# A change to a kernel

A Trainium2 kernel in raw Bass. Each change is traced through the code before it is run; then its result is given, and at the end why.

## The inputs

From the reference program:

~~~python
D_MODEL = 1024
BATCH = 1
SEQ = 512
DEPTH = 2
NORM_EPS = 1e-6
D_FF = 2816
D_MIX = D_MODEL
MLA_HEADS = 8
MLA_NOPE_DIM = 64
MLA_ROPE_DIM = 32
MLA_V_DIM = 64
MLA_QK_DIM = MLA_NOPE_DIM + MLA_ROPE_DIM
MLA_Q_RANK = 256
MLA_KV_RANK = 128
MLA_WIDTH = MLA_HEADS * MLA_V_DIM
ROPE_THETA = 10000.0
Q_BLOCK = 128
CONV_WIDTH = D_MIX // 4
CONV_KERNEL = 31
HY_WIDTH = D_MIX - MLA_WIDTH - CONV_WIDTH
HY_ORDER = 2
HY_SHORT_KERNEL = 3
HY_EMB_DIM = 33
HY_FILTER_DIM = 64
HY_FAST_DECAY_PCT = 0.3
HY_SLOW_DECAY_PCT = 1.5
HY_DECAY_TARGET = 1e-2
HY_FILTER_OUT = HY_ORDER * 2 * HY_WIDTH
IN_MLA_Q = MLA_Q_RANK
IN_MLA_KV = MLA_KV_RANK
IN_MLA_KPE = MLA_ROPE_DIM
IN_CONV = 2 * CONV_WIDTH
IN_HY = (HY_ORDER + 1) * HY_WIDTH
OFF_Q = 0
OFF_KV = OFF_Q + IN_MLA_Q
OFF_KPE = OFF_KV + IN_MLA_KV
OFF_CONV = OFF_KPE + IN_MLA_KPE
OFF_HY = OFF_CONV + IN_CONV
IN_COLS = OFF_HY + IN_HY
DEPTH_2 = 1
MEM_LEN = 256
HEAD_DIM = 64
NSA_HEADS = 16
NSA_KV_GROUPS = 4
CMP_LEN = 32
CMP_STRIDE = 16
def setup_inputs(seed=0):
    out = dict(first_inputs(seed))
    for name, value in second_inputs(seed + 1).items():
        if name != "x":
            out[name + "_2"] = value
    return out
def setup_inputs(seed=0):
    import zlib
    import numpy as np
    out = dict(_drawn_inputs(seed))
    spreads = {}
    factors = {'conv_ln_b': 2.895,
     'hy_filt_freq': 5.54,
     'g_mix_2': 3.128,
     'cmp_pos_k_2': 64.0,
     'cmp_pos_v_2': 64.0,
     'b_rg_a_2': 33.855,
     'b_rg_i_2': 8.0,
     'g_mem_2': 8.0,
     'g_mlp_2': 10.204,
     'g_final_2': 8.065,
     'conv_b_2': 3.632}
    for name, (base, spread) in spreads.items():
        noise = np.random.default_rng([zlib.crc32(name.encode()), seed]).standard_normal(out[name].shape)
        drawn = base * np.exp(spread * noise) if base else spread * noise
        out[name] = __import__('jax').numpy.asarray(drawn.astype(out[name].dtype))
    for name, factor in factors.items():
        out[name] = (out[name] * factor).astype(out[name].dtype)
    return out
~~~

## The kernel

This version passes the check below. Parts that the changes do not touch are left out, as marked.

~~~python
import itertools
import math
from contextlib import ExitStack
import numpy as np
import concourse.bass as bass
from concourse import mybir
F32 = mybir.dt.float32
F32R = mybir.dt.float32r
I32 = mybir.dt.int32
ALU = mybir.AluOpType
ACT = mybir.ActivationFunctionType
AX = mybir.AxisListType
P = 128
# ... lines 14 to 16 left out
KC = D // P
F = 2816
PARTS = (12, 10)
DEPTH = 2
EPS = 1e-6
HEADS, NOPE, ROPE, VDIM = 8, 64, 32, 64
# ... lines 23 to 32 left out
NCMP = (T - 32) // 16 + 1
CPAD = 32
# ... lines 35 to 42 left out
RING = 4
SPLIT = 2
PIECES = 4
SLOT = 12 * P
# ... lines 47 to 56 left out
def column_places():
    at, places = 0, {}
    for layer in range(DEPTH):
# ... lines 60 to 66 left out
def stream():
# ... lines 68 to 73 left out
        for part in parts:
            add(8, per * part)
            add(part, 8)
    for _ in range(DEPTH):
# ... lines 78 to 86 left out
    for name, count in BLOCKS2:
        at[name] = first[8]
        first[8] += count
# ... lines 90 to 100 left out
    before = FIRST[s - 1] if s else 0
# ... lines 102 to 104 left out
class Walk:
    def __init__(self):
        self.n = self.m = self.aux = self.sq = self.norm = self.full = self.split = 0
# ... lines 108 to 116 left out
    def bank(self):
        self.m += 1
        return self.m - 1
def at_turn(base, per, i):
    return base if i is None else i * per + base
def build(nc, d):
# ... lines 123 to 125 left out
    with ctx:
# ... lines 127 to 129 left out
        K1 = 1024
        KB2 = T * 4
        X_AT, U_AT, RING_AT = 0, 16 * K1, 48 * K1
        H_AT = 96 * K1
        TMP_AT = 144 * K1
# ... lines 135 to 139 left out
        w_raw = [place(f"w_raw{i}", [P, SLOT], F32, RING_AT + i * SLOT * 4) for i in range(RING)]
        w_hi = [place(f"w_hi{i}", [P, SLOT], F32R, RING_AT + (4 + i) * SLOT * 4) for i in range(SPLIT)]
        w_lo = [place(f"w_lo{i}", [P, SLOT], F32R, RING_AT + (6 + i) * SLOT * 4) for i in range(SPLIT)]
        h_hi = place("h_hi", [P, 12, T], F32R, H_AT)
        h_lo = place("h_lo", [P, 12, T], F32R, H_AT + 24 * K1)
        sq = [place(f"sq{i}", [P, T], F32, TMP_AT + i * KB2) for i in range(2)]
        std = place("std", [P, T], F32, TMP_AT + 2 * KB2)
        rinv = place("rinv", [P, T], F32, TMP_AT + 3 * KB2)
        full = [place(f"full{i}", [P, T], F32, TMP_AT + (4 + i) * KB2) for i in range(3)]
# ... lines 149 to 155 left out
        ones = place("ones", [P, P], F32, at + 512)
        rot = place("rot", [P, P], F32, at + 1024)
        mx, nb, sums, e0, ri = (place(name, [P, 8, 8], F32, at + 1536 + 256 * k)
                                for k, name in enumerate(("mx", "nb", "sums", "e0", "ri")))
        weighed, inverse = mx[:, 0, :], nb[:, 0, :]
        mxc, sumc, ric, floors = (place(name, [P, 8], F32, at + 1536 + 5 * 256 + 32 * k)
                                  for k, name in enumerate(("mxc", "sumc", "ric", "floors")))
        assert at + 1536 + 5 * 256 + 4 * 32 <= 175 * K1
        R_AT = 175 * K1
        def mid(name, shape, at, dt=F32):
            return place(name, shape, dt, at)
        hm_q = mid("hm_q", [P, 4, T], H_AT)
        a_in = mid("a_in", [P, 2, T], R_AT + 8 * K1)
        g_sig = mid("g_sig", [P, 2, T], R_AT + 12 * K1)
        y_mla = mid("y_mla", [P, 4, T], R_AT + 8 * K1)
# ... lines 171 to 174 left out
        f_w4 = mid("f_w4", [HYF, 1024], R_AT)
        decay = [mid(f"decay{i}", [P, T], R_AT + (4 + 10 * i) * K1) for i in range(2)]
        f_h = [mid(f"f_h{i}", [HYF, T], R_AT + (6 + 2 * i) * K1) for i in range(2)]
        f_n = mid("f_n", [P, T], R_AT + 10 * K1)
        f_a = mid("f_a", [P, T], R_AT + 12 * K1)
        f_sum = mid("f_sum", [P, 2, 2, HYC], R_AT + 8 * K1)
        f_front = mid("f_front", [P, 2, HYC], R_AT + 12 * K1)
        f_z = mid("f_z", [EMB, T], R_AT + 16 * K1)
        f_w1 = mid("f_w1", [EMB, HYF], R_AT + 18 * K1)
        f_w23 = mid("f_w23", [HYF, 2, HYF], R_AT + 18 * K1 + 256)
        fsum = mid("fsum", [P, TB, 2, HYC], R_AT + 16 * K1)
        fdif = mid("fdif", [P, TB, 2, HYC], R_AT + 24 * K1)
        dft = mid("dft", [P, 2, 2, 2, T // 2], R_AT)
        spec = mid("spec", [P, 2, 2, 2, 2, HYC], R_AT + 16 * K1)
# ... lines 189 to 195 left out
        y_spec = mid("y_spec", [P, 2, 2, 2, HYC], H_AT + 40 * K1)
        odds1 = [odds[0], mid("odds_last", [P, T], R_AT + 14 * K1)]
        v_tok1 = mid("v_tok1", [P, TB, HYC], U_AT + 28 * K1)
        v_pm1 = mid("v_pm1", [P, 2, 2, HYC], U_AT + 16 * K1)
        prod1 = mid("prod1", [P, 2, 2, HYC], U_AT + 20 * K1)
        y_spec1 = mid("y_spec1", [P, 2, 2, 2, HYC], U_AT + 24 * K1)
        y_pm1 = hy[:, 0:2, :].rearrange("p s (h c) -> p s h c", h=2)
        HYENA = ((odds, v_tok, v_pm, prod, y_pm, y_spec), (odds1, v_tok1, v_pm1, prod1, y_pm1, y_spec1))
        qn, kvn = hm_q[:, 0:2, :], hm_q[:, 2:3, :]
        q_all = mid("q_all", [P, HEADS, T], H_AT + 16 * K1)
        k_all = mid("k_all", [P, HEADS, T], H_AT + 32 * K1)
        v_all = mid("v_all", [P, TB, T], U_AT)
# ... lines 208 to 213 stand in the diff
        w_ra = mid("w_ra", [P, 2, KC, P], H_AT)
        xc = [mid(f"xc{i}", [P, T], H_AT + (8 + 2 * i) * K1) for i in range(2)]
        kx = mid("kx", [P, 2, MEM], H_AT + 12 * K1)
        vx = mid("vx", [P, 2, MEM], H_AT + 14 * K1)
        rs, sqt, gm1, rw, ra, rh = (mid(name, [P, T], H_AT + (16 + 2 * i) * K1)
                                    for i, name in enumerate(("rs", "sqt", "gm1", "rw", "ra", "rh")))
        lamt = mid("lamt", [P, 8, KC], H_AT + 28 * K1)
        mem_t = mid("mem_t", [P, KC, MEM], R_AT + 20 * K1)
        mem_sq = mid("mem_sq", [P, KC, MEM], H_AT + 29 * K1)
        mem_hi = mid("mem_hi", [P, KC, MEM], H_AT + 29 * K1, F32R)
        mem_lo = mid("mem_lo", [P, KC, MEM], H_AT + 37 * K1, F32R)
        qx = mid("qx", [P, 2, T], R_AT + 16 * K1)
        ox = mid("ox", [P, 2, T], R_AT + 28 * K1)
        w_xo = mid("w_xo", [P, 2, D], R_AT + 20 * K1)
# ... lines 228 to 235 left out
        c_blk = mid("c_blk", [P, 16, GROUPS, NCMP], R_AT + 20 * K1)
# ... lines 237 to 264 left out
        w_loaded = [sem(f"w_loaded{i}") for i in range(RING)]
        w_hi_ready = sem("w_hi_ready")
        w_split = sem("w_split")
        gemm_done = sem("gemm_done")
# ... lines 269 to 271 left out
        sq_used = sem("sq_used")
        sum_done = sem("sum_done")
# ... lines 274 to 281 left out
        dve_link = sem("dve_link")
        vec_ready = sem("vec_ready")
# ... lines 284 to 325 left out
        even_taken = sem("even_taken")
# ... lines 327 to 344 left out
        def col(name, layer, k, rows=P):
            c = places[(name, layer) if layer is not None else name] + k
# ... lines 347 to 351 left out
        def wait_taken(eng, m, i=None):
            eng.wait_ge(taken[m % 4], at_turn(m // 4 + 1, 1, i))
        def weights(n, k):
            hi = w_hi[n % SPLIT][:, 0:k * P].rearrange("p (k n) -> p k n", n=P)
            lo = w_lo[n % SPLIT][:, 0:k * P].rearrange("p (k n) -> p k n", n=P)
            return hi, lo
        def mixer_banks(w):
# ... lines 359 to 361 left out
            at["norm q"] = w.bank()
            at["norm kv"] = w.bank()
            at["back", 0] = [w.small() for _ in range(2)]
# ... lines 365 to 367 left out
            at["turned q"] = [w.bank() for _ in range(2)]
            return at
        ORDER = range(TB)
        KEEP = [full[0], full[1], full[2], sg[0]]
# ... lines 372 to 401 left out
        def _(sp):
# ... lines 403 to 406 left out
            for k, first, count in plan:
                src = d[f"w{k}"]
                def load(j, i=None):
                    slot = (n + j) % RING
                    if i is not None or n + j >= RING:
                        sp.wait_ge(w_split, at_turn(n + j - RING + 1, RING, i))
                    index = first + j if i is None else i * RING + (first + j)
                    block_ = src[bass.ds(index, 1)].rearrange("o p f -> (o p) f")
                    sp.dma_start(w_raw[slot][:, 0:k * P], block_).then_inc(w_loaded[slot], 16)
                if count % RING:
                    for j in range(count):
                        load(j)
                else:
                    for j in range(RING):
                        load(j)
                    with sp.Fori(1, count // RING) as i:
                        for j in range(RING):
                            load(j, i)
                n += count
            for c in range(KC):
                sp.wait_ge(out_ready, c + 1)
                sp.dma_start(d["out"][:, c, :], out_t[:, c, :]).then_inc(out_written, 16)
# ... lines 429 to 446 stand in the diff
                    pool.wait_ge(w_hi_ready, at_turn(m + 1, RING, i))
                    size = k * P // PIECES
                    for q in range(PIECES):
# ... lines 450 to 456 stand in the diff
                    for j in range(RING):
                        split(j)
                    with pool.Fori(1, count // RING) as i:
                        for j in range(RING):
                            split(j, i)
                n += count
        @block.tensor
        def _(pe):
            w = Walk()
            def open_bank(m, i=None):
                if i is not None or m >= 4:
                    pe.wait_ge(taken[m % 4], at_turn(m // 4, 1, i))
                return ring[m % 4]
            def multiply(n, out, k, rhs_hi, rhs_lo, i=None, ready=None, order=None):
                pe.wait_ge(w_split, at_turn(n + 1, RING, i))
                hi, lo = weights(n, k)
                for s, c in enumerate(order or range(k)):
                    if ready is not None:
                        ready(s)
                    pe.matmul(out, hi[:, c, :], rhs_hi(c), start=(s == 0), stop=False)
                    pe.matmul(out, hi[:, c, :], rhs_lo(c), start=False, stop=False)
                    mm = pe.matmul(out, lo[:, c, :], rhs_hi(c), start=False, stop=(s == k - 1))
                mm.then_inc(gemm_done, 1)
            def of_u(ready=None):
                n, m = w.gemm()
                multiply(n, open_bank(m)[:, :], KC, lambda c: u_hi[:, c, :], lambda c: u_lo[:, c, :],
                         ready=ready)
            def u_arrives(c):
                pe.wait_ge(u_ready, w.split - KC + c + 1)
            def norm(tiles, size=T, split=True, m=None):
                m = w.bank() if m is None else m
                out = open_bank(m)
                for c in range(tiles):
                    pe.wait_ge(sq_ready, w.sq + 1)
                    pe.matmul(out[:, 0:size], ones[:, :], sq[w.sq % 2][:, 0:size], start=(c == 0),
                              stop=(c == tiles - 1)).then_inc(sq_used, 1)
                    w.sq += 1
                w.full += tiles
                w.norm += 1
                if split:
# ... lines 497 to 513 stand in the diff
                w.n += count
# ... lines 515 to 527 stand in the diff
                    def down(j, i):
                        ready = (lambda c: pe.wait_ge(h_ready, w.hid + c + 1)) if i is None and j == 0 else None
                        multiply(w.n + j, open_bank(w.m + j, i)[:, :], part, lambda c: h_hi[:, c, :],
                                 lambda c: h_lo[:, c, :], i, ready)
                    looped(8, down)
                    w.hid += part
                    if steps and p == 0:
                        filter_products(layer, at)
                        at += 1
            def filter_products(layer, at):
                if 1 <= at < 4:
                    l = at - 1
                    if l == 0:
# ... lines 541 to 546 left out
                elif at >= 4:
# ... lines 548 to 614 left out
            def pairs(units):
# ... lines 616 to 626 left out
                for s in range(steps + 2):
# ... lines 628 to 642 left out
                    if now:
                        pe.wait_ge(exp_done, p0 + parts_of(units, 2 * s))
                        pe.wait_ge(rope_done, w.rope)
                        for b in range(2):
                            for e, (u, _) in enumerate(now):
# ... lines 648 to 651 left out
                    def project(gap, gaps):
                        nonlocal at
                        end = FIRST[s] + CHUNKS[s] * (gap + 1) // gaps if s < steps else at
                        for g in range(at, end):
                            b, c = divmod(g, KC)
                            n, m = marks[b]
                            if c == 0:
                                open_beside(b, m)
                                pe.wait_ge(w_split, n + 1)
                            hi, lo = weights(n, KC)
                            bank = beside[b % 2]
                            pe.matmul(bank[:, :], hi[:, c, :], u_hi[:, c, :], start=(c == 0), stop=False,
                                      skip_group_check=True)
                            pe.matmul(bank[:, :], hi[:, c, :], u_lo[:, c, :], start=False, stop=False,
                                      skip_group_check=True)
                            mm = pe.matmul(bank[:, :], lo[:, c, :], u_hi[:, c, :], start=False, stop=(c == KC - 1),
                                           skip_group_check=True)
                            if c == KC - 1:
                                mm.then_inc(gemm_done, 1)
                        at = end
# ... lines 672 to 675 left out
                    project(next(gap), gaps)
                    if first:
# ... lines 678 to 683 left out
                        project(next(gap), gaps)
                        pe.wait_ge(c_taken, last[0][0]["head"] // 2 + 1)
                    for g in range(groups):
# ... lines 687 to 710 left out
                        project(next(gap), gaps)
                    if last:
# ... lines 713 to 719 left out
                        for b in range(2):
                            for c in range(groups):
                                end = b == 1 and c == groups - 1
                                for e, (u, k) in enumerate(last):
# ... lines 724 to 733 left out
            def rope_product(raw, rows, cols_, m_raw, mark=None):
                a, m = w.small() if mark is None else mark
                out = open_bank(m)
                if m_raw is not None:
# ... lines 738 to 741 left out
            def mixer(layer):
                a, m = w.small()
                out = open_bank(m)
                pe.wait_ge(f_total, layer + 1)
                for o in range(2):
                    for c in range(2):
                        mm = pe.matmul(out[:, 2 * o + c:2 * o + c + 1], f_sum[:, 0, o, P * c:P * c + P], ones[:, 0:1],
                                       start=(o == 0 and c == 0), stop=True, skip_group_check=True)
                mm.then_inc(aux_done, 1)
                norm_x()
# ... lines 752 to 754 left out
                def project_in(k):
                    n, m = at["in", k]
                    multiply(n, open_bank(m)[:, :], KC, lambda c: u_hi[:, c, :], lambda c: u_lo[:, c, :],
                             ready=u_arrives if k == 0 else None)
                def turn(o):
# ... lines 760 to 763 left out
                    else:
                        pe.wait_ge(vec_ready, v0 + 4)
# ... lines 766 to 771 left out
                def forward(o, j):
# ... lines 773 to 775 left out
                    elif o == 1:
# ... lines 777 to 785 left out
                def back(o, c, j, out):
# ... lines 787 to 794 left out
                for at_, k in enumerate(W_IN[0:11]):
# ... lines 796 to 804 left out
                f0 = w.full
                norm(2, split=False, m=at["norm q"])
                norm(1, split=False, m=at["norm kv"])
                pe.wait_ge(first_tables_in, 32 * (layer + 1))
                outs = [open_bank(m) for a, m in at["back", 0]]
                for j in range(2):
                    pe.wait_ge(vec_ready, v0 + j + 1)
                    for c in range(2):
                        mm = back(0, c, j, outs[c])
# ... lines 814 to 818 left out
                for g, (a, m) in enumerate(at["rope q"]):
                    out = open_bank(m)
# ... lines 821 to 831 left out
                for t, (a, m) in enumerate(at["v"]):
                    pe.matmul(open_bank(m)[:, :], kvn[:, 0, P * t:P * t + P], w_kvb[:, 1, :], start=True,
                              stop=True).then_inc(aux_done, 1)
                for hp in range(0, HEADS, 2):
                    a, m = at["plain"][hp]
                    pe.matmul(open_bank(m)[:, :], w_kvb[:, 0, NOPE * hp:NOPE * hp + P], kvn[:, 0, :],
                              start=True, stop=True).then_inc(aux_done, 1)
                    a, m = at["plain"][hp + 1]
                    out = open_bank(m)
# ... lines 841 to 844 left out
                for g, m in enumerate(at["turned q"]):
                    out = open_bank(m)
                    wait_taken(pe, at["rope q"][g][1])
                    pe.matmul(out[:, :], rot[:, :], htmp[g][:, :], start=True, stop=True).then_inc(rope_turned, 1)
                def sums_of_squares(out, tiles=2, first=True, last=True):
                    for c in range(tiles):
                        pe.wait_ge(sq_ready, w.sq + 1)
                        pe.matmul(out[:, :], ones[:, :], sq[w.sq % 2][:, :], start=(first and c == 0),
                                  stop=(last and c == tiles - 1), skip_group_check=True).then_inc(sq_used, 1)
                        w.sq += 1
                    if last:
                        w.norm += 1
                def beside_slot(s):
                    if s in (2, 3, 4, 5):
# ... lines 859 to 861 left out
                        mm = back(1, c, j, banks[3 + 2 * c])
                        if j == 1:
                            mm.then_inc(back_done, 1)
                    elif s == 7:
                        pe.wait_ge(act_ready, w.act + 6)
                    elif s == 12:
                        pe.wait_ge(vec_ready, v0 + 8)
                        sums_of_squares(banks[3])
                    elif s == 15:
                        pe.wait_ge(vec_ready, v0 + 11)
                        for t in range(2):
                            mm = pe.matmul(banks[5][:, :], ones[:, :], y_conv[:, t, :], start=(t == 0), stop=(t == 1))
                        mm.then_inc(mean_done, 1)
                    elif s == 20:
                        pe.wait_ge(root_in, 4 * layer + 1)
                        sums_of_squares(banks[3])
                    elif s == 26:
                        pe.wait_ge(vec_ready, v0 + 13)
                        sums_of_squares(banks[5], last=False)
                    elif s == 31:
                        pe.wait_ge(root_in, 4 * layer + 2)
                        sums_of_squares(banks[3])
                    elif s == 33:
                        sums_of_squares(banks[5], 1, first=False, last=False)
                pe.wait_ge(odd_taken, 4 * layer + 4)
                pe.wait_ge(even_taken, 4 * layer + 4)
                pe.wait_ge(vec_ready, v0 + 7)
                attention(mla_units(), beside_slot)
                w.full += 8
                w.act += 8
                w.vec += 15
                w.split += 8
                late = (6, 7, 4, 5, 0, 1, 2, 3)
                halves = {}
                def half(j, begin, end):
                    n = w.n + j
# ... lines 898 to 904 stand in the diff
                        c, out = late[i], halves[j][:, :]
                        pe.matmul(out, hi[:, c, :], u_hi[:, c, :], start=(i == 0), stop=False, skip_group_check=True)
                        pe.matmul(out, hi[:, c, :], u_lo[:, c, :], start=False, stop=False, skip_group_check=True)
                        mm = pe.matmul(out, lo[:, c, :], u_hi[:, c, :], start=False, stop=(i == KC - 1),
                                       skip_group_check=True)
                    if end == KC:
                        mm.then_inc(gemm_done, 1)
# ... lines 912 to 929 stand in the diff
            pe.wait_ge(vec_ready, 1)
# ... lines 931 to 943 stand in the diff
            w.loads += 1
            w.vec += 1
            w.act += 2
            for t in range(KC):
                for k in range(3):
                    of_u(u_arrives if t == 0 and k == 0 else None)
                if t == 0:
                    pe.wait_ge(small_in, 16 * w.loads)
                wait_taken(pe, w.m - 3)
                for k in range(2):
                    a, m = w.small()
                    pe.matmul(open_bank(m)[:, :], w_ra[:, k, t, :], xc[t % 2][:, :], start=True,
                              stop=True).then_inc(aux_done, 1)
                if t == 4:
                    pe.wait_ge(mem_squared, 1)
                    a, m = w.small()
                    out = open_bank(m)
                    for c in range(KC):
                        mm = pe.matmul(out[:, 0:MEM], ones[:, :], mem_sq[:, c, :], start=(c == 0), stop=(c == KC - 1))
# ... lines 963 to 969 left out
            for k in range(2):
                n, m = w.gemm()
                multiply(n, open_bank(m)[:, 0:MEM], KC, lambda c: mem_hi[:, c, :], lambda c: mem_lo[:, c, :])
            for k in range(2):
                n, m = w.gemm()
                out = open_bank(m)
                pe.wait_ge(w_split, n + 1)
                hi, lo = weights(n, KC)
                for tc in range(2):
                    for c in range(KC):
                        for q, (a_, b_) in enumerate(((mem_hi, hi), (mem_lo, hi), (mem_hi, lo))):
# ... lines 981 to 983 left out
                mm.then_inc(gemm_done, 1)
            kx_ready = w.m - 1
            def cross(k):
                if k < 8:
                    hp, i = divmod(k, TB)
                    if k == 0:
                        for m in range(kx_ready - 5, kx_ready + 1):
                            wait_taken(pe, m)
                        pe.wait_ge(vec_ready, w.vec)
# ... lines 993 to 1020 left out
            for side in range(2):
# ... lines 1022 to 1034 left out
                pe.wait_ge(vec_ready, w.vec)
                hid = []
                for mh in range(2):
                    a, m = w.small()
                    out = open_bank(m)
# ... lines 1040 to 1050 left out
                out = open_bank(m)
# ... lines 1052 to 1069 left out
            for k in range(4):
# ... lines 1071 to 1077 left out
                out = open_bank(m)
# ... lines 1079 to 1084 left out
            a, m = w.small()
            out = open_bank(m)
            wait_taken(pe, src)
            for t in range(TB):
                mm = pe.transpose(out[:, 48 * t:48 * t + 48], sg[0][0:48, P * t:P * t + P], ident[0:48, 0:48])
            mm.then_inc(aux_done, 1)
            wait_taken(pe, v_ready)
            w.loads += 1
            pe.wait_ge(small_in, 16 * w.loads)
            pairs(nsa_units())
            w.split += KC
            def project2(j, i):
                ready = u_arrives if i is None and j == 0 else None
# ... lines 1098 to 1104 stand in the diff
        def _(act):
            w = Walk()
            def done(n, i=None):
                act.wait_ge(gemm_done, at_turn(n + 1, 4, i))
            def take(dst, src, m, func=ACT.Copy, **kw):
                return act.activation(dst, src, func, **kw).then_inc(taken[m % 4], 1)
            def small_load(dst, src):
                act.dma_start(dst, src).then_inc(small_in, 16)
                w.loads += 1
            def to_high(dst):
                act.wait_ge(u_full, w.full + 1)
                act.activation(dst, full[w.split % 3][:, 0:dst.shape[-1]], ACT.Copy).then_inc(u_hi_ready, 1)
                w.full += 1
                w.split += 1
            def norm(srcs, dim, ready, highs=None, size=T, between=None, m=None):
                for c, s in enumerate(srcs):
                    ready(c)
                    if w.sq >= 2:
                        act.wait_ge(sq_used, w.sq - 1)
                    act.activation(sq[w.sq % 2][:, 0:size], s, ACT.Square).then_inc(sq_ready, 1)
                    w.sq += 1
                if between is not None:
                    between()
                m = w.bank() if m is None else m
                act.wait_ge(sq_used, w.sq)
                if w.norm:
                    act.wait_ge(rinv_ready, w.norm)
                take(std[:, 0:size], ring[m % 4][:, 0:size], m, ACT.Sqrt, scale=1.0 / dim, bias=col("eps", None, 0))
                w.norm += 1
                if highs is None:
                    w.full += len(srcs)
                else:
                    for dst in highs:
                        to_high(dst)
            def norm_x(ready, scaled_later=False, split=True, over_operands=False):
                for c in range(KC):
                    ready(c)
                    if w.sq >= 2:
                        act.wait_ge(sq_used, w.sq - 1)
                    act.activation(sq[w.sq % 2][:, :], x[:, c, :], ACT.Square).then_inc(sq_ready, 1)
                    w.sq += 1
                    if scaled_later and not over_operands:
                        to_high(u_hi[:, c, :])
                if over_operands:
                    for c in range(KC):
                        to_high(u_hi[:, c, :])
                m = w.bank()
                w.sums += 1
                act.wait_ge(sum_done, w.sums)
                if w.norm:
                    act.wait_ge(rinv_ready, w.norm)
                take(std[:, :], ring[m % 4][:, :], m, ACT.Sqrt, scale=1.0 / D, bias=col("eps", None, 0))
                w.norm += 1
                if not split:
                    w.full += KC
                elif not scaled_later:
                    for c in range(KC):
                        to_high(u_hi[:, c, :])
# ... lines 1163 to 1166 left out
            def looped(count, per, body):
                body(None)
                with act.Fori(1, count // per) as i:
                    body(i)
            def ffn(parts, per, steps=None, layer=0):
                at = 0
                for p, part in enumerate(parts):
                    first = 0
                    def chunk(i, c):
                        if per == 2:
                            wait_taken(act, w.m + 2 * c, i)
                            act.activation(sg[c % 2][:, :], full[c % 2][:, :], ACT.Silu).then_inc(gate_ready, 1)
# ... lines 1179 to 1183 left out
                        act.wait_ge(hid_full, at_turn(w.hid + c + 1, 4 // per, i))
                        act.sem_inc(act_tick, 1)
                        dst = h_hi[:, first + c, :] if i is None else \
                            h_hi[:, bass.ds(i * (4 // per) + first + c, 1), :].rearrange("p o t -> p (o t)")
                        act.activation(dst, htmp[c % 2][:, :], ACT.Copy).then_inc(h_hi_ready, 1)
# ... lines 1189 to 1191 left out
                    for count in steps[p] if steps else (per * part,):
                        looped(count, 4, turn)
                        w.n += count
                        w.m += count
                        w.hid += count // per
                        first += count // per
# ... lines 1198 to 1219 left out
            def filter_sines(layer, at):
                if at == 0 and layer == 0:
# ... lines 1222 to 1224 left out
                    for k, (table, angle) in enumerate(((sinq, f_a), (cosq, f_n))):
                        act.wait_ge(vec_ready, w.vec + k + 1)
# ... lines 1227 to 1231 left out
                elif 1 <= at < 4:
# ... lines 1233 to 1235 left out
                elif at == 4:
# ... lines 1237 to 1239 left out
                elif at == 5:
# ... lines 1241 to 1279 left out
            def pairs(units):
# ... lines 1281 to 1284 left out
                for s in range(steps + 2):
# ... lines 1286 to 1290 left out
                    for b in ended:
# ... lines 1292 to 1299 left out
                        elif kind == "gm2":
                            if m_out is not None:
# ... lines 1302 to 1343 left out
            def mixer(layer):
                m_x = w.m - KC
                w.small()
                norm_x(lambda c: wait_taken(act, m_x + c))
# ... lines 1348 to 1350 left out
                for k in W_IN[0:8]:
# ... lines 1352 to 1355 left out
                    elif k >= 4:
# ... lines 1357 to 1360 left out
                def square(src):
                    if w.sq >= 2:
                        act.wait_ge(sq_used, w.sq - 1)
                    act.activation(sq[w.sq % 2][:, :], src, ACT.Square).then_inc(sq_ready, 1)
                    w.sq += 1
# ... lines 1366 to 1396 left out
                for name, dim, used in (("norm q", QRANK, 1), ("norm kv", KVRANK, 0)):
                    act.wait_ge(sq_used, w.sq - used)
                    act.wait_ge(rinv_ready, w.norm)
                    m = at[name]
                    take(std[:, :], ring[m % 4][:, :], m, ACT.Sqrt, scale=1.0 / dim, bias=col("eps", None, 0))
                    w.norm += 1
                w.full += 3
                for g, (a, m) in enumerate(at["rope q"]):
# ... lines 1405 to 1409 left out
                for t, (a, m) in enumerate(at["v"]):
                    small_done(a)
                    take(v_all[:, t, :], ring[m % 4][:, :], m)
                for hp in range(0, HEADS, 2):
                    for dst, (a, m) in zip((k_all, q_all), at["plain"][hp:hp + 2]):
                        small_done(a)
                        act.activation(dst[0:NOPE, hp, :], ring[m % 4][0:NOPE, :], ACT.Copy)
                        take(dst[0:NOPE, hp + 1, :], ring[m % 4][NOPE:P, :], m)
                def deviation(src, used, dim):
                    act.wait_ge(sq_used, used)
                    act.wait_ge(rinv_ready, w.norm)
                    act.activation(std[:, :], src, ACT.Sqrt, scale=1.0 / dim, bias=col("eps", None, 0)).then_inc(root_in, 1)
                    w.norm += 1
# ... lines 1423 to 1425 left out
                i0, sq0 = w.item, w.sq
# ... lines 1427 to 1429 left out
                def beside_slot(s):
# ... lines 1431 to 1435 left out
                    elif s in (8, 10):
                        act.wait_ge(vec_ready, v0 + 8 + (s - 8) // 2)
                        square(hy[:, 4 + (s - 8) // 2, :])
                    elif s == 13:
                        deviation(banks[3][:, :], sq0 + 2, HYC)
                    elif s in (17, 18):
                        act.wait_ge(vec_ready, v0 + 12 + s - 17)
                        square(y_conv[:, s - 17, :])
                    elif s == 21:
                        deviation(banks[3][:, :], sq0 + 4, CONVC)
                    elif s in (22, 23):
                        act.wait_ge(back_done, 2 * (layer + 1))
                        high(s - 16, hy[:, s - 18, :], w.full + s - 21)
                    elif s in (24, 25):
                        squared_tile(s - 24)
                    elif s in (27, 28):
                        act.wait_ge(vec_ready, v0 + 14 + s - 27)
                        act.activation(y_conv[:, s - 27, :], y_conv[:, s - 27, :], ACT.Silu,
                                       bias=col("ln_b", layer, s - 27)).then_inc(act_ready, 1)
                    elif s == 29:
# ... lines 1456 to 1458 left out
                    elif s == 31:
                        squared_tile(2)
                    elif s == 32:
# ... lines 1462 to 1464 left out
                for t in range(2):
                    high(4 + t, y_conv[:, t, :], w.full + 3 + t)
                deviation(banks[5][:, :], w.sq, 512)
                w.full += 4
# ... lines 1469 to 1481 left out
            for layer in range(DEPTH):
                if layer:
                    load_filter(layer)
                norm_x((lambda c: None) if layer == 0 else x_updated, scaled_later=True)
                ffn(PARTS, 2, STEPS1, layer)
                mixer(layer)
                norm_x(x_updated, scaled_later=True, over_operands=True)
                ffn(PARTS, 2)
            norm_x(x_updated, split=False)
            u0 = w.full
            norm([x[:, c, :] for c in range(KC)], D, lambda c: act.wait_ge(u_full, u0 - KC + c + 1), high_tiles())
# ... lines 1493 to 1501 left out
            for t in range(KC):
# ... lines 1503 to 1505 left out
                if t >= 2:
                    act.wait_ge(vec_ready, v0 + t - 1)
# ... lines 1508 to 1510 left out
                if t >= 1:
                    act.wait_ge(vec_ready, v0 + t)
                take(gm1[:, :], ring[m % 4][:, :], m, ACT.Sigmoid)
                for k, (dst, b) in enumerate(((rs, "b_a"), (isg, "b_i"))):
                    a, m = w.small()
                    small_done(a)
                    take(dst[:, :], ring[m % 4][:, :], m, ACT.Sigmoid, bias=col(b, None, t))
# ... lines 1518 to 1531 left out
                elif t == 3:
                    act.wait_ge(mem_in, 16)
                    act.activation(mem_sq[:, :, :], mem_t[:, :, :], ACT.Square).then_inc(mem_squared, 1)
                elif t == 4:
                    a, m = w.small()
                    small_done(a)
                    take(std[:, 0:MEM], ring[m % 4][:, 0:MEM], m, ACT.Sqrt, scale=1.0 / D, bias=col("eps", None, 0))
                elif t == 6:
# ... lines 1540 to 1542 left out
            act.wait_ge(vec_ready, w.vec)
# ... lines 1544 to 1574 left out
            for side in range(2):
                if side == 1:
                    act.wait_ge(vec_ready, w.vec)
                for k in range(2):
# ... lines 1579 to 1581 left out
                    for half in range(2):
                        rows = slice(HD * half, HD * half + HD)
                        act.activation(c_dup[0:HD, 2 * k + half, :], src[rows, :], ACT.Copy)
                        ins = act.activation(c_dup[HD:P, 2 * k + half, 0:T - 1], src[rows, 1:T], ACT.Copy)
# ... lines 1586 to 1612 left out
                else:
                    small_load(w_xo[:, :, :], d["w_xo"])
                    for e in range(2):
                        dst = v_cmp[CPAD * e:CPAD * e + NCMP, :, e, :]
                        src = ring[m % 4][CPAD * e:CPAD * e + NCMP, 0:GROUPS * HD]\
                            .rearrange("p (g c) -> p g c", c=HD)
                        if e == 0:
                            act.activation(dst, src, ACT.Copy)
                        else:
                            take(dst, src, m)
# ... lines 1623 to 1652 left out
            norm_x(x_updated, scaled_later=True, over_operands=True)
            ffn(PARTS2, 1)
            norm_x(x_updated, split=False)
        @block.vector
        def _(dve):
# ... lines 1658 to 1665 left out
            def done(n, i=None):
                dve.wait_ge(gemm_done, at_turn(n + 1, 4, i))
            def small_done(a):
                dve.wait_ge(aux_done, a + 1)
            def arrived(ins):
                w.vec += 1
                return ins.then_inc(vec_ready, 1)
            def norm(srcs, gains, outs=None, lows=None, highs=None, size=T, signal=None, gathered=False, m=None,
                     root=None):
                if root is None:
                    m = w.bank() if m is None else m
                    if not gathered:
                        w.sq += len(srcs)
# ... lines 1679 to 1681 left out
                if w.full:
                    dve.wait_ge(u_full, w.full)
                if w.hid:
                    dve.wait_ge(hid_full, w.hid)
                dve.reciprocal(rinv[:, 0:size], std[:, 0:size]).then_inc(rinv_ready, 1)
                w.norm += 1
                dve.wait_ge(rinv_ready, w.norm)
                count = len(srcs)
                for c in range(count + 1):
                    if c < count:
                        if outs is not None:
                            out = outs[c]
                        else:
                            out = full[(w.split + c) % 3][:, 0:size]
# ... lines 1696 to 1699 left out
                    if c >= 1 and outs is None:
                        dve.wait_ge(u_hi_ready, w.split + c)
                        dve.tensor_tensor(lows[c - 1], full[(w.split + c - 1) % 3][:, 0:size],
                                          highs[c - 1].bitcast(F32), ALU.subtract).then_inc(u_ready, 1)
                w.full += count
                if outs is None:
                    w.split += count
            def x_tiles():
                return [x[:, c, :] for c in range(KC)]
            def norm_x(name, layer, gathered=True):
                norm(x_tiles(), lambda c: col(name, layer, c), lows=[u_lo[:, c, :] for c in range(KC)],
                     highs=[u_hi[:, c, :] for c in range(KC)], gathered=gathered)
            def pass_over_x(scale, gains=None, over_operands=False):
                def scaled(c):
# ... lines 1714 to 1717 left out
                    dve.tensor_scalar(full[(w.split + c) % 3][:, :], x[:, c, :], gains(c), None,
# ... lines 1719 to 1724 left out
                for c in range(KC + 1):
# ... lines 1726 to 1735 left out
                    if c:
                        dve.wait_ge(sq_ready, w.sq + 1)
                        square = sq[w.sq % 2][:, :]
                        if c == 1:
                            dve.tensor_copy(std[:, :], square).then_inc(sq_used, 1)
                        else:
                            dve.wait_ge(sq_used, w.sq)
                            dve.tensor_tensor(std[:, :], std[:, :], square, ALU.add).then_inc(sq_used, 1)
# ... lines 1744 to 1752 left out
                if gains is not None:
# ... lines 1754 to 1757 left out
                    dve.wait_ge(u_full, w.full)
                    if w.hid:
                        dve.wait_ge(hid_full, w.hid)
                    dve.reciprocal(rinv[:, :], std[:, :]).then_inc(rinv_ready, 1)
                    w.norm += 1
                    dve.wait_ge(rinv_ready, w.norm)
            def looped(turns, body):
                body(None)
                with dve.Fori(1, turns) as i:
                    body(i)
# ... lines 1768 to 1779 left out
            def ffn(parts, per, gains=None, steps=None, layer=0):
                at = 0
                for p, part in enumerate(parts):
                    first = 0
                    def chunk(i, c):
                        turn_size = 4 // per
                        hid = htmp[c % 2][:, :]
                        if per == 2:
                            gate, up = w.m + 2 * c, w.m + 2 * c + 1
# ... lines 1789 to 1792 left out
                            dve.tensor_tensor(hid, ring[up % 4][:, :], rinv[:, :],
                                              ALU.mult).then_inc(taken[up % 4], 1)
                            dve.wait_ge(gate_ready, at_turn(w.gate + c + 1, turn_size, i))
                            wait_taken(dve, up, i)
                            dve.tensor_tensor(hid, hid, sg[c % 2][:, :], ALU.mult).then_inc(hid_full, 1)
                        else:
                            m = w.m + c
                            dve.wait_ge(act_ready, at_turn(w.act + c + 1, 4, i))
# ... lines 1801 to 1805 left out
                        dst = h_lo[:, first + c, :] if i is None else \
# ... lines 1807 to 1809 left out
                        dve.wait_ge(h_hi_ready, at_turn(w.hid + c + 1, turn_size, i))
# ... lines 1811 to 1843 left out
            def filter_angles(layer, at):
                if at == 0 and layer == 0:
# ... lines 1846 to 1851 left out
                    dve.wait_ge(vec_ready, w.vec)
# ... lines 1853 to 1942 left out
            def pairs(units, take_tile):
# ... lines 1944 to 1949 left out
                for s in range(steps + 2):
# ... lines 1951 to 1982 left out
                    for b in extras:
# ... lines 1984 to 1987 left out
                        if kind == "q":
# ... lines 1989 to 1991 left out
                            dve.tensor_tensor(q2[:, t, :], out, sq[0][:, :], ALU.add).then_inc(taken[m % 4], 1)
# ... lines 1993 to 2024 left out
            def mixer(layer):
# ... lines 2026 to 2069 left out
                def through(o, j):
# ... lines 2071 to 2075 left out
                    dve.wait_ge(vec_ready, w.vec)
# ... lines 2077 to 2088 left out
                def gated(o, ch):
                    dve.wait_ge(vec_ready, w.vec)
# ... lines 2091 to 2173 left out
                def inverted(i, quarter):
                    part = slice(P * quarter, P * quarter + P)
                    if quarter == 0:
                        dve.wait_ge(root_in, 4 * layer + i)
                        dve.wait_ge(u_full, w.full)
                        dve.wait_ge(vec_ready, w.vec)
# ... lines 2180 to 2188 left out
                def beside_slot(s):
# ... lines 2190 to 2202 left out
                    elif s in (19, 20):
                        dve.wait_ge(rinv_ready, w.norm)
# ... lines 2205 to 2208 left out
                    elif s in (26, 27):
                        dve.wait_ge(rinv_ready, w.norm)
# ... lines 2211 to 2219 left out
                dve.wait_ge(rinv_ready, w.norm)
# ... lines 2221 to 2258 left out
            dve.sem_inc(vec_ready, 1)
# ... lines 2260 to 2262 left out
            def causal_conv(t):
                m = mark(t)
                dve.wait_ge(gemm_done, n0 + 3 * t + 1)
# ... lines 2266 to 2402 left out
def shape_constants():
# ... lines 2404 to 2406 left out
    half = ROPE // 2
# ... lines 2408 to 2440 left out
    back = win.copy()
    back[0] = 0.0
# ... lines 2443 to 2450 left out
def layout(a):
    k = shape_constants()
    w = {8: [], 10: [], 12: []}
    def ffn(i, name):
        gate, up, down = (a[f"{name}_w_{x}"][i] for x in ("gate", "up", "down"))
        first = 0
        for part in PARTS:
# ... lines 2458 to 2485 left out
    for part in PARTS2:
# ... lines 2487 to 2546 left out
~~~

## The check

Each version is built for the chip and then run in the instruction-level simulator with its race detector on. The run must end, and the outputs must be finite and agree with the reference within bounds. A version can fail by a data race, a semaphore race, a deadlock, NaN or inf, wrong values, a read of memory that it has not written, or a refusal by the build. The simulator fills memory that was never written with NaN and refuses most reads of bytes that still belong to an earlier tile. The race detector takes semaphore waits and drains, with what follows from them, as order. Queue order serves between TensorE's matmuls and transposes, except in the row-tile case below; on another engine it does not order a compute instruction's write after an earlier compute instruction's read, whatever the distance. It also counts as data races, when nothing orders them, two engines on one PSUM bank and 32-partition quadrant, reads included; two matmuls from different row tiles of one tiling mode into one bank and quadrant; and two Pool instructions in which different Q7 cores both read or both write the same 16 partitions, the cores being counted from each operand's start partition. A wait on an engine's compute instruction covers its earlier compute instructions. Most reads of SBUF or PSUM bytes last written under another tensor's name are refused, padding included.

## Change 1, to the kernel above

~~~diff
--- before.py
+++ after.py
@@ -208,6 +208,8 @@
         w_qn = mid("w_qn", [P, 2, HEADS * NOPE], R_AT + 8 * K1)
         w_qr = mid("w_qr", [P, 2, HEADS * ROPE], R_AT + 12 * K1)
         w_kvb = mid("w_kvb", [P, 2, T], TMP_AT + 7 * KB2)
+        w_extra = [[mid(f"w_extra_{part}{j}", [P, KC * P], R_AT + (16 + 8 * j + 4 * e) * K1, F32R)
+                    for e, part in enumerate(("hi", "lo"))] for j in range(2)]
         pt = [mid(f"pt{i}", [P, 1, TB, P], R_AT + 2 * i * K1) for i in range(4)]
         y2 = mid("y2", [P, KC, T], R_AT)
         gm0 = mid("gm0", [P, 2, T], R_AT + 16 * K1)
@@ -429,18 +431,17 @@
             sp.wait_ge(out_written, 16 * KC)
         @block.gpsimd
         def _(pool):
-            n = 0
+            n = layer = 0
             for k, first, count in plan:
-                def split(j, i=None):
+                def split(j, i=None, dst=None, back=SPLIT):
                     m = n + j
                     raw = w_raw[m % RING][:, 0:k * P]
-                    hi = w_hi[m % SPLIT][:, 0:k * P]
-                    lo = w_lo[m % SPLIT][:, 0:k * P]
+                    hi, lo = dst or (w_hi[m % SPLIT][:, 0:k * P], w_lo[m % SPLIT][:, 0:k * P])
                     pool.wait_ge(w_loaded[m % RING], at_turn(16 * (m // RING + 1), 16, i))
                     if i is not None:
                         pool.sem_inc(pool_tick, 1)
                     if i is not None or m >= SPLIT:
-                        pool.wait_ge(gemm_done, at_turn(m - SPLIT + 1, RING, i))
+                        pool.wait_ge(gemm_done, at_turn(m - back + 1, RING, i))
                         if i is not None:
                             pool.sem_inc(pool_tick, 1)
                     pool.tensor_scalar(hi, raw, 1.0, 1.0, ALU.mult, ALU.mult).then_inc(w_hi_ready, 1)
@@ -450,7 +451,16 @@
                         part = slice(q * size, q * size + size)
                         ins = pool.tensor_tensor(lo[:, part], raw[:, part], hi[:, part].bitcast(F32), ALU.subtract)
                     ins.then_inc(w_split, 1)
-                if count % RING:
+                if (k, count) == (8, 8) and layer < DEPTH:
+                    for j in range(2):
+                        split(j)
+                    pool.wait_ge(vec_ready, 1 + 15 * layer + 6)
+                    for j in range(2):
+                        split(2 + j, dst=[w[:, :] for w in w_extra[j]], back=4)
+                    for j in range(4, 8):
+                        split(j, back=4 if j < 6 else SPLIT)
+                    layer += 1
+                elif count % RING:
                     for j in range(count):
                         split(j)
                 else:
@@ -497,17 +507,21 @@
                     w.split += tiles
             def norm_x(split=True):
                 m = w.bank()
-                out = open_bank(m)
                 w.sq += KC
-                pe.wait_ge(sq_used, w.sq)
-                pe.matmul(out[:, :], ones[:, :], std[:, :], start=True, stop=True).then_inc(sum_done, 1)
                 w.full += KC
                 w.norm += 1
                 if split:
                     w.split += KC
-            def looped(count, body):
+                square_sums(m)
+            def square_sums(m):
+                out = open_bank(m)
+                pe.wait_ge(sq_used, w.sq)
+                pe.matmul(out[:, :], ones[:, :], std[:, :], start=True, stop=True).then_inc(sum_done, 1)
+            def looped(count, body, behind_first=None):
                 for j in range(4):
                     body(j, None)
+                    if j == 0 and behind_first is not None:
+                        behind_first()
                 with pe.Fori(1, count // 4) as i:
                     for j in range(4):
                         body(j, i)
@@ -515,13 +529,20 @@
                 w.m += count
             def ffn(parts, per, steps=None, layer=0):
                 at = 0
+                m_sums = w.bank()
+                w.sq += KC
+                w.full += KC
+                w.norm += 1
+                w.split += KC
                 for p, part in enumerate(parts):
+                    behind = (lambda: square_sums(m_sums)) if p == 0 else None
                     def up(j, i):
                         ready = u_arrives if i is None and j == 0 and p == 0 else None
                         multiply(w.n + j, open_bank(w.m + j, i)[:, :], KC, lambda c: u_hi[:, c, :],
                                  lambda c: u_lo[:, c, :], i, ready)
                     for count in steps[p] if steps else (per * part,):
-                        looped(count, up)
+                        looped(count, up, behind)
+                        behind = None
                         if steps:
                             filter_products(layer, at)
                             at += 1
@@ -898,7 +919,8 @@
                     if begin == 0:
                         pe.wait_ge(w_split, n + 1)
                         halves[j] = open_bank(w.m + j)
-                    hi, lo = weights(n, KC)
+                    hi, lo = weights(n, KC) if j < 2 else (w_[:, :].rearrange("p (k n) -> p k n", n=P)
+                                                           for w_ in w_extra[j - 2])
                     for i in range(begin, end):
                         if j == 0:
                             u_arrives(i)
@@ -912,18 +934,17 @@
                 for j in range(2):
                     half(j, 0, 2)
                 sums_of_squares(banks[5], 1, first=False)
-                for j in range(2):
+                for j in (2, 3):
+                    half(j, 0, 2)
+                for j in range(4):
                     half(j, 2, 4)
-                for j in range(2):
+                for j in range(4):
                     half(j, 4, KC)
                 def project(j, i):
                     multiply(w.n + j, open_bank(w.m + j, i)[:, :], KC, lambda c: u_hi[:, c, :],
                              lambda c: u_lo[:, c, :], i)
-                for j in (2, 3):
+                for j in range(4, 8):
                     project(j, None)
-                with pe.Fori(1, 2) as i:
-                    for j in range(4):
-                        project(j, i)
                 w.n += 8
                 w.m += 8
             pe.wait_ge(consts_in, 16 * 3)
@@ -931,13 +952,11 @@
             w.vec += 1
             w.loads += 2
             for layer in range(DEPTH):
-                norm_x()
                 ffn(PARTS, 2, STEPS1, layer)
                 if layer == 0:
                     w.vec += 2
                     w.act += 2
                 mixer(layer)
-                norm_x()
                 ffn(PARTS, 2)
             norm_x(split=False)
             norm(KC)
@@ -1098,7 +1117,6 @@
                 multiply(w.n + j, open_bank(w.m + j, i)[:, :], KC, lambda c: u_hi[:, c, :],
                          lambda c: u_lo[:, c, :], i, ready)
             looped(8, project2)
-            norm_x()
             ffn(PARTS2, 1)
             norm_x(split=False)
         @block.scalar
~~~

### Trace

1. The hunks, in order.
- 208: new F32R tensors `w_extra[j][e]`, shape [P, 1024], 4 KiB each, at `R_AT + (16 + 8*j + 4*e) KiB`.
- 429: Pool `split` gains `dst` and `back`; the `gemm_done` wait becomes `m - back + 1`.
- 450: new Pool branch for `(k, count) == (8, 8) and layer < DEPTH`, unrolled, with a `vec_ready` wait; blocks 2 and 3 go to `w_extra`.
- 497: PE `norm_x` is split into counters and `square_sums(m)`; `looped` gains `behind_first`.
- 515: PE `ffn` takes the norm's bank and counters and issues `square_sums` after the first up block.
- 898, 912: `half` reads `w_extra` for j = 2, 3; four banks open at once; blocks 4 to 7 unrolled.
- 931, 1098: `norm_x()` calls before `ffn` removed on PE.

2. Space and legality. The offsets are R_AT + 16, 20, 24, 28 KiB, ending at R_AT + 32 KiB = 207 KiB = 211,968 bytes. Existing `ox` ([P, 2, T] at R_AT + 28 KiB) and `fdif` (8 KiB at R_AT + 24 KiB) end at the same byte, so the top does not move. The dtype is F32R like `w_hi`; `hi[:, part].bitcast(F32)` works on the AP `w[:, :]`; Pool touches SBUF only. `size` = 8·128/4 = 256, four pieces cover all 1024 columns of `lo`.

3. Which plan entry does the new branch catch? `stream` has `for part in parts: add(8, per * part)`, `add(part, 8)`. For `PARTS`, up entries have k = 8 with counts 24 and 20, or pieces of them under `STEPS1`; down entries have k = 12 or 10. Does the first (8, 8) entry belong to the mixer's output projection? PE loops `for count in steps[p]` through `looped(count, up)`, with counts that are multiples of 4. `filter_products` is called once per step plus once after down of part 0, and it handles `at` up to at least 5, so 24 and 20 are cut into several steps; a step of 8 is plausible. `STEPS1`, `add` and the body of `stream` are left out, so whether the plan is cut the same way cannot be read. A wrong match would make Pool wait for `vec_ready` ≥ 7 inside the first FFN, a deadlock. The printed `add(8, per * part)` shows an uncut entry, which leaves the projection as the first (8, 8).

4. The wait `pool.wait_ge(vec_ready, 1 + 15 * layer + 6)`: 7 for layer 0, 22 for layer 1. What is `v0` in the mixer? On PE: `pe.wait_ge(vec_ready, 1)`, a `w.vec += 1` before the layer loop, then `if layer == 0: w.vec += 2` after the first `ffn`, then `mixer`, which ends with `w.vec += 15`. ACT agrees on the extra two: `filter_sines` at `at == 0 and layer == 0` waits `vec_ready, w.vec + k + 1` for k = 0, 1. So `v0` is at least 3 for layer 0 and at least 18 for layer 1. The Pool constant leaves out those two: 7 is at most `v0 + 4`, 22 is at most `v0 + 4`, where the form of the expression reads as `v0 + 6`.

5. What occupies the bytes? `spec`, [P, 2, 2, 2, 2, HYC] at R_AT + 16 KiB, is 16·256·4 = 16 KiB: R_AT + 16 to 32 KiB, exactly the four `w_extra` tensors. What do the counts stand for? PE waits `v0 + j + 1` before `back(0, c, j, ...)`: counts 1 and 2 are the two spectral products of order 0. `turn` waits `v0 + 4` in its second branch: counts 3 and 4 are the gated result feeding order 1. After that come `forward(1, j)` on PE and `through(1, j)` on DVE, counts 5 and 6; `back(1, c, j, ...)` then runs in attention slots 2 to 5 behind `pe.wait_ge(vec_ready, v0 + 7)`. The body of `through` is left out; the numbering places the order-1 products, the last users of the filter spectrum, at `v0 + 5` and `v0 + 6`.

6. When does Pool reach the write? `split(0)` and `split(1)` wait `gemm_done` ≥ n − 1 and ≥ n: all input-projection blocks done. `split(2, back=4)` waits `w_loaded`, and `gemm_done` ≥ n + 2 − 4 + 1 = n − 1, already met. The load of block n + 2 waits `w_split` ≥ n − 1, also met early. So Pool's `tensor_scalar` into `w_extra_hi0` is ordered only after the last input block and DVE count `v0 + 4`. A wait on count `v0 + 4` covers DVE's earlier instructions, not `through(1, 0)` and `through(1, 1)`. Can `gemm_done` ≥ n imply them? It follows PE's waits before the last input block. The printed loop runs `W_IN[0:11]`, then the q and kv norms, then `back(0)` waiting only `v0 + 1` and `v0 + 2`; order 1 depends on `back(0)`, then gating, turn and forward. A later input block likely does not sit behind DVE's count 6; lines 814 to 818 are left out. Pool's writes into R_AT + 16 to 32 KiB stand unordered against DVE's reads of `spec`.

7. How does it show? The Pool write comes right after `v0 + 4`, while `through(1, j)` still needs a transpose and a forward transform. The write lands first or alongside; nothing orders write and read, which is a data race. The read may instead be refused as bytes last written under the name `w_extra_*`.

8. Slot reuse. Block n + 4 writes `w_hi[0]`, last used by block n: wait `gemm_done` ≥ n + 1, right. Block n + 5: ≥ n + 2, right. Block n + 6 writes slot 0 after block n + 4: `m − 1` = n + 5, right; n + 7 waits n + 6. The last pass `half(j, 4, KC)` increments `gemm_done` in order 0, 1, 2, 3. Blocks 2 and 3 split before any of the four complete, so `pe.wait_ge(w_split, n + 1)` in `half` is met without a cycle.

9. Banks in `half`. `open_bank(w.m + j)` for j = 0 to 3 gives four distinct ring banks, each with its `taken` wait. `project(j, None)` for j = 4 to 7 waits `taken` ≥ (m + j)//4, equal to the old loop's `i = 1` value, and `w_split` ≥ n + j + 1.

10. The moved `square_sums`. `m_sums` = M, up blocks use M + 1 to M + 4. Block M + 1 opens bank (M + 1) % 4 with its own wait; `square_sums` follows with `open_bank(M)` and `sq_used` ≥ `w.sq`; block M + 4 waits for the take of M. Is there a cycle? Block 0 needs `u_ready` for all tiles. With `scaled_later=True` ACT issues every `to_high` before `act.wait_ge(sum_done, w.sums)`, and DVE's `pass_over_x` loop precedes its `reciprocal`. `u_arrives` uses `w.split − KC + c + 1` with the same counter values as before. This closes on ACT's order.

11. Weighing. Steps 8 to 10 close. Step 3 leaves a deadlock possible on unseen plan lines only. Steps 4 to 7 rest on printed counters: the Pool wait falls two counts short, on every schedule, of the DVE work that still uses `spec`. The expected first failure is a race between Pool's write of `w_extra` and DVE's read of `spec` in layer 0; a stale-name read is second.

Verdict before the run: it fails with a data race (chance of passing: 14 in 100).

### Result

The version failed with a data race.

~~~text
RaceCondition: Single-core race (core 0)
READ(spec_109) without proper synchronization with prior op WRITE(w_extra_lo0_132) which is Pool instruction #387, but this READ is only synchronized with Pool instructions through #375.
Prior Instruction I-1806 :  PL TensorTensor wait:S[w_hi_ready]>=77 out=[dt.float32r@w_extra_lo0_132_set:[[1024, 128], [1, 256]]] in=[dt.float32@w_raw0_52_set:[[1536, 128], [1, 256]], dt.float32@w_extra_hi0_131_set:[[1024, 128], [1, 256]]] op=AluOpType.subtract 
Current Instruction I-21125 : DVE TensorTensor wait:S[even_taken]>=3 out=[dt.float32@prod1_123_set:[[1024, 128], [1, 1024]]] in=[dt.float32@v_pm1_122_set:[[1024, 128], [1, 1024]], dt.float32@spec_109_set+1024:[[4096, 128], [256, 2], [2048, 2], [1, 256]]] op=AluOpType.mult  update:S[dve_link]++1
~~~

## Why change 1 failed

Another version passed the same check. Against the failing version:

~~~diff
--- before.py
+++ after.py
@@ -454,7 +454,7 @@
                 if (k, count) == (8, 8) and layer < DEPTH:
                     for j in range(2):
                         split(j)
-                    pool.wait_ge(vec_ready, 1 + 15 * layer + 6)
+                    pool.wait_ge(vec_ready, 3 + 15 * layer + 6)
                     for j in range(2):
                         split(2 + j, dst=[w[:, :] for w in w_extra[j]], back=4)
                     for j in range(4, 8):
~~~

The change puts the four `w_extra` tensors at `R_AT + 16` to `R_AT + 32` KiB, the same 16 KiB as `spec`. Pool's writes there are gated by `pool.wait_ge(vec_ready, 1 + 15 * layer + 6)`, 7 for layer 0. The constant omits the two counts added before the first mixer (`if layer == 0: w.vec += 2`): the mixer's base is 3, so 7 is base + 4, not base + 6.

Pool therefore split block 2 early. I-1806 writes the first 256 columns of `w_extra_lo0` (R_AT + 20 to 21 KiB). I-21125, DVE's order-1 product into `prod1`, reads `spec` from element 1024, byte R_AT + 20 KiB. It waits on `even_taken` ≥ 3 and is ordered with Pool only through #375; the write is #387. The rule, from the message and the check: a write and a read of the same bytes on two engines need a semaphore chain between them.

The repair, `3 + 15 * layer + 6`, waits for 9 and 24, likely the count that follows the last order-1 product (those lines are left out). It orders the overwrite after the read, a cure. A chip could be harmed: the Trainium skill's "Trainium Architecture — The Big Picture" says engines synchronize only through semaphores, so DVE could multiply weight data as the spectrum (not run).

The trace in hindsight. The forecast was right. Step 4 decided it: the Pool constant lacks the two counts of `w.vec += 2`, exactly what the repair adds (7 to 9, 22 to 24). Step 5 named the victim, `spec`. Step 5's placing of the order-1 products at `v0 + 5` and `v0 + 6` rested on left-out lines; the message confirms an order-1 read into `prod1`, and the pass fits the numbering. Step 6 guessed that `gemm_done` gave no cover; the race confirms it. Step 3's possible deadlock rested on the unseen plan; the passing version keeps that branch and ends, so it is absent in the simulator. Step 7's alternative, a refusal by name, was not what the message reported.

To carry over. When a change places a new buffer over a live one and gates the first write with a hand-written semaphore constant, rebuild that constant from the running counter (`w.vec`) of the other engines, one-off increments included, and check that it reaches the count of the old tensor's last reader.
